# A change to a kernel

A Trainium2 kernel in raw Bass. Each change is traced through the code before it is run; then its result is given, and at the end why.

## The inputs

From the reference program:

~~~python
D_MODEL = 1024
BATCH = 1
SEQ = 1024
DEPTH = 1
DEC_BATCH = 8
DEC_SEQ = 8
PAST_LEN = 4096
PAGE_SIZE = 128
HD = 64
NSA_HEADS = 8
NSA_KV_HEADS = 2
NSA_GROUP = NSA_HEADS // NSA_KV_HEADS
NSA_BLOCK = 64
NSA_TOPN = 16
NSA_WINDOW = 512
NSA_KINDS = 6
DIFF_HEADS = 4
DIFF_VD = 2 * HD
D_FF = 2816
Q_BLOCK = 128
EPS = 1e-6
FORCE_SCORE = 1e4
SPLITS = (NSA_HEADS * HD, NSA_KINDS * NSA_KV_HEADS * HD, 3 * NSA_HEADS,
          DIFF_HEADS * 2 * HD, DIFF_HEADS * 2 * HD, DIFF_HEADS * DIFF_VD, 2 * D_MODEL)
IN_WIDTH = sum(SPLITS)
kernel_name = 'nsa_diffattn_macaron_hybrid_step'
_drawn_inputs = setup_inputs
def setup_inputs(seed: int = 0) -> dict:
    key = jax.random.key(seed)
    k = jax.random.split(key, 40)
    f32 = jnp.float32
    def nrm(i, shape, scale):
        return scale * jax.random.normal(k[i], shape, f32)
    def gain(i, n):
        return 1.0 + 0.05 * jax.random.normal(k[i], (DEPTH, n), f32)
    n_pages = PAST_LEN // PAGE_SIZE
    n_used = DEC_BATCH * n_pages
    n_pool = (5 * n_used + 3) // 4
    page_table = jax.random.permutation(k[3], n_pool)[:n_used].reshape(DEC_BATCH, n_pages).astype(jnp.int32)
    win_buf = min(NSA_WINDOW, PAST_LEN)
    return {
        'x_prompt': nrm(0, (BATCH, SEQ, D_MODEL), 1.0),
        'x_sample': nrm(1, (DEC_BATCH, DEC_SEQ, D_MODEL), 1.0),
        'cache_nsa_kv': nrm(2, (DEPTH, n_pool, PAGE_SIZE, 4, NSA_KV_HEADS, HD), 1.0),
        'cache_diff_kv': nrm(4, (DEPTH, n_pool, PAGE_SIZE, 2, DIFF_HEADS, 2 * HD), 1.0),
        'state_win_kv': nrm(5, (DEPTH, DEC_BATCH, win_buf, 2, NSA_KV_HEADS, HD), 1.0),
        'page_table': page_table,
        'g_ffn1_pre': gain(6, D_MODEL),
        'ffn1_w1': nrm(7, (DEPTH, D_MODEL, D_FF), D_MODEL ** -0.5),
        'ffn1_w3': nrm(8, (DEPTH, D_MODEL, D_FF), D_MODEL ** -0.5),
        'ffn1_w2': nrm(9, (DEPTH, D_FF, D_MODEL), D_FF ** -0.5),
        'g_ffn1_post': gain(10, D_MODEL),
        'g_mix_pre': gain(11, D_MODEL),
        'w_in': nrm(12, (DEPTH, D_MODEL, IN_WIDTH), D_MODEL ** -0.5),
        'cmp_w1': nrm(13, (DEPTH, 2, NSA_BLOCK, HD, HD), (NSA_BLOCK * HD) ** -0.5),
        'cmp_b1': nrm(14, (DEPTH, 2, HD), 0.02),
        'cmp_w2': nrm(15, (DEPTH, 2, HD, HD), HD ** -0.5),
        'lambda_qk': nrm(16, (DEPTH, 4, HD), 0.1),
        'g_diff_subln': gain(17, DIFF_VD),
        'w_up_nsa': nrm(18, (DEPTH, NSA_HEADS * HD, D_MODEL), (NSA_HEADS * HD) ** -0.5),
        'w_up_diff': nrm(19, (DEPTH, DIFF_HEADS * DIFF_VD, D_MODEL), (DIFF_HEADS * DIFF_VD) ** -0.5),
        'w_out': nrm(20, (DEPTH, D_MODEL, D_MODEL), D_MODEL ** -0.5),
        'g_mix_post': gain(21, D_MODEL),
        'g_ffn2_pre': gain(22, D_MODEL),
        'ffn2_w1': nrm(23, (DEPTH, D_MODEL, D_FF), D_MODEL ** -0.5),
        'ffn2_w3': nrm(24, (DEPTH, D_MODEL, D_FF), D_MODEL ** -0.5),
        'ffn2_w2': nrm(25, (DEPTH, D_FF, D_MODEL), D_FF ** -0.5),
        'g_ffn2_post': gain(26, D_MODEL),
    }
def setup_inputs(seed=0):
    import zlib
    import numpy as np
    out = dict(_drawn_inputs(seed))
    spreads = {}
    factors = {'cmp_b1': 8.0, 'g_ffn2_post': 3.533}
    for name, (base, spread) in spreads.items():
        noise = np.random.default_rng([zlib.crc32(name.encode()), seed]).standard_normal(out[name].shape)
        drawn = base * np.exp(spread * noise) if base else spread * noise
        out[name] = __import__('jax').numpy.asarray(drawn.astype(out[name].dtype))
    for name, factor in factors.items():
        out[name] = (out[name] * factor).astype(out[name].dtype)
    return out
~~~

## The kernel

This version passes the check below. Parts that the changes do not touch are left out, as marked.

~~~python
from contextlib import ExitStack
import concourse.bass as bass
from concourse import mybir
F32 = mybir.dt.float32
F32R = mybir.dt.float32r
I32 = mybir.dt.int32
ALU = mybir.AluOpType
ACT = mybir.ActivationFunctionType
AX = mybir.AxisListType.X
P = 128
D = 1024
KD = D // P
# ... lines 13 to 166 left out
def ffn(nc, G, stage, w1, w3, w2, g_pre, g_post):
    rounds = KF // 2
    with ExitStack() as ctx:
# ... lines 170 to 175 left out
        with ExitStack() as inner:
# ... lines 177 to 193 left out
            def piece_source(g, j):
                if j < 4:
                    wt = (w1, w3)[j % 2]
# ... lines 197 to 318 left out
NSA_H, KVH, GRP, HD, DIFF_H = 8, 2, 4, 64, 4
# ... lines 320 to 337 left out
        before = NG_COL // P // 2
# ... lines 339 to 600 left out
                for c in range(2):
                    dve.wait_ge(exped[c], g * U + u + 1)
                dve.reciprocal(inv[:, u % 4, :], total[:, u % 4, :]).then_inc(inverted, 1)
                dve.wait_ge(inverted, g * U + u + 1)
                dve.tensor_scalar(p0, p0, inv[:, u % 4, 0:1], None, ALU.mult).then_inc(scaled, 1)
                dve.tensor_tensor(inv[:, u % 4, 1:2], inv[:, u % 4, 1:2], G.nlam[:], ALU.mult).then_inc(weighed, 1)
                dve.wait_ge(scaled, g * U + u + 1)
                dve.wait_ge(weighed, g * U + u + 1)
                dve.scalar_tensor_tensor(p0, p1, inv[:, u % 4, 1:2], p0, ALU.mult, ALU.add).then_inc(combined, 1)
            with dve.Fori(0, rounds) as g:
                for u in range(U + 1):
                    if u < U:
                        negated_scores(g, u, 0)
                    if u >= 1:
                        combine(g, u - 1)
                    if u < U:
                        negated_scores(g, u, 1)
        @block.scalar
        def _(act):
            def exps(g, u):
                n = (u % TILES + 1) * P
                if u == 0:
                    act.wait_ge(biased[1], g * U)
                    for j in range(2):
                        act.activation(bias[:, j, :], G.causal[:], ACT.Copy, scale=G.slopes[:, bass.ds(g * 2 + j, 1)]).then_inc(bias_made, 1)
                for c in range(2):
                    act.wait_ge(biased[c], g * U + u + 1)
                    act.activation(probs[:, u % 4, c, 0:n], probs[:, u % 4, c, 0:n], ACT.Exp, bias=nmax[:, u % 4, c:c + 1], scale=-1.0,
                                   accum_out=total[:, u % 4, c:c + 1]).then_inc(exped[c], 1)
            def copy_t(g, u):
                n = (u % TILES + 1) * P
                act.wait_ge(t_ready, g * U + u + 1)
                act.wait_ge(pv_done, g * U + max(u - 1, 0))
                act.activation(aT[:, u % 2, 0:n], G.ps[:, 4:6, :].rearrange("p a n -> p (a n)")[:, 0:n], ACT.Copy).then_inc(t_copied, 1)
            def copy_o(g, u):
                i, j = u % TILES, u // TILES
                act.wait_ge(pv_done, g * U + u + 1)
                act.activation(G.od[:, i, bass.ds(g * (2 * VD) + j * VD, VD)], G.ps[:, 6 + u % 2, 0:VD], ACT.Copy).then_inc(o_copied, 1)
            with act.Fori(0, rounds) as g:
                for u in range(U + 3):
                    if 2 <= u < U + 2:
                        copy_t(g, u - 2)
                    if u < U:
                        exps(g, u)
                    if u >= 3:
                        copy_o(g, u - 3)
PAGE = 128
PAGES = 32
BLK = 64
NBLK = 64
N_POOL = 320
def compress(nc, G):
    trio = 3
    chunk = trio * PAGES // 2
    share = chunk // 3
    rounds = (NB + 1) // trio
    npages = trio * PAGES
    with ExitStack() as ctx:
        def sb(name, shape, dt=F32):
            return ctx.enter_context(nc.sbuf_tensor(f"cp_{name}", shape, dt))
        w1 = sb("w1", [P, 2, HD, 2 * HD])
        w2k, w2v, b1 = sb("w2k", [P, 2, KVH, P]), sb("w2v", [P, 2, HD]), sb("b1", [P, 2])
        pages = sb("pages", [P, 2, chunk, 2, KVH, HD])
        hid = sb("hid", [P, 2, npages, KVH])
        sem = sem_maker(nc, ctx, "cp")
        cleared, w1_cleared, weights_in, table_in = sem("cleared"), sem("w1_cleared"), sem("weights_in"), sem("table_in")
        hid_ready, hid_done = sem("hid_ready"), [sem(f"hid_done{kind}") for kind in range(2)]
        page_in = [[sem(f"page_in{c}_{s}") for s in range(3)] for c in range(2)]
        multiplied = [sem(f"multiplied{c}") for c in range(2)]
        c_ready, c_copied = sem("c_ready"), sem("c_copied")
        block = ctx.enter_context(nc.Block())
        unroll = 8
        def load_pages(eng, which, g, c, s):
            eng.wait_ge(table_in, 16)
            eng.wait_ge(multiplied[c], g)
            with eng.Fori(0, share // unroll) as p:
                _, numbers = nc.values_load_multi_w_load_instructions(
                    G.pt[0:1, bass.ds(g * npages + c * chunk + s * share + p * unroll, unroll)], engines=[which], min_val=0, max_val=N_POOL - 1)
                for n, page in enumerate(numbers):
                    eng.dma_start(pages[:, c, bass.ds(p * unroll + (s * share + n), 1), :, :, :].rearrange("t a k h d -> t (a k h d)"),
# ... lines 681 to 689 stand in the diff
            load_pages(pool, mybir.EngineType.Pool, rounds - 1, 0, 2)
            pool.wait_ge(multiplied[1], rounds - 1)
            pool.dma_start(pages[:, 1, share:share + TILES, :, :, :].rearrange("t a k h d -> t a (k h d)"),
                           G.nsa_p[:, 0:2 * P].rearrange("(a t) n -> t a n", t=P)).then_inc(page_in[1][2], 16)
        @block.sync
        def _(sp):
            sp.dma_start(G.pt[:], G.page_table).then_inc(table_in, 16)
            with sp.Fori(0, rounds) as g:
                for c in range(2):
                    load_pages(sp, mybir.EngineType.SP, g, c, 0)
        @block.tensor
        def _(pe):
            def hidden(g, c, last=False):
                for s in range(3):
                    pe.wait_ge(page_in[c][s], g * (16 * share) + (16 * share, 0, 16)[s if last else 0])
                for kind in range(2):
                    pe.wait_ge(hid_done[kind], g * 2 + c)
                    for d in range(HD):
                        mm = pe.matmul(G.ps[:, kind, 0:chunk * KVH], w1[:, kind, d, :], pages[:, c, :, kind, :, d],
                                       start=(d == 0), stop=(d == HD - 1))
                        if d == HD - 1 and kind == 0:
                            mm.then_inc(hid_ready, 1)
                mm.then_inc(multiplied[c], 1)
            def project_blocks(g):
                pe.wait_ge(hid_done[0], g * 2 + 2)
                pe.wait_ge(c_copied, g)
                for half in range(2):
                    keys = G.ps[:, 2, 0:2 * npages].rearrange("d (a b) -> d a b", b=2)[:, :, half]
                    for h in range(KVH):
                        pe.matmul(keys, w2k[:, half, h, :], hid[:, 0, :, h], start=(h == 0), stop=(h == KVH - 1))
                pe.wait_ge(hid_done[1], g * 2 + 2)
                for s in range(trio):
                    for half in range(2):
                        for h in range(KVH):
                            last = pe.matmul(G.ps[half * PAGES:(half + 1) * PAGES, 3, s * P + h * HD:s * P + (h + 1) * HD],
                                             hid[:, 1, s * PAGES:(s + 1) * PAGES, h], w2v[:, half, :], start=True, stop=True)
                last.then_inc(c_ready, 1)
            pe.wait_ge(weights_in, 16 * 12)
            with pe.Fori(0, rounds - 1) as g:
                hidden(g, 0)
                hidden(g, 1)
                project_blocks(g)
            hidden(rounds - 1, 0)
            hidden(rounds - 1, 1, last=True)
            project_blocks(rounds - 1)
        @block.scalar
        def _(act):
            def load(g, c):
                load_pages(act, mybir.EngineType.Activation, g, c, 1)
            load(0, 0)
            act.wait_ge(cleared, 3)
            act.wait_ge(w1_cleared, 1)
            for kind in range(2):
                for half in range(2):
                    part = slice(half * HD, (half + 1) * HD)
                    act.dma_start(w1[part, kind, :, part], G.cmp_w1[kind]).then_inc(weights_in, 16)
                    for h in range(KVH):
                        dst = w2k[part, half, h, h * HD:(h + 1) * HD] if kind == 0 else w2v[part, half, :]
                        if kind == 0 or h == 0:
                            act.dma_start(dst, G.cmp_w2[kind]).then_inc(weights_in, 16)
            for half in range(2):
                act.dma_start(b1[half * HD:(half + 1) * HD, :], G.cmp_b1).then_inc(weights_in, 16)
            def gelu(g, c):
                for kind in range(2):
                    ready, count = ((hid_ready, g * 2 + c + 1), (multiplied[c], g + 1))[kind]
                    act.wait_ge(weights_in, 16 * 12)
                    act.wait_ge(ready, count)
                    act.wait_ge(c_ready, g)
                    act.activation(hid[:, kind, c * chunk:(c + 1) * chunk, :], G.ps[:, kind, 0:chunk * KVH].rearrange("p (a h) -> p a h", h=KVH),
                                   ACT.Gelu_apprx_tanh, bias=b1[:, kind:kind + 1]).then_inc(hid_done[kind], 1)
            load(0, 1)
            with act.Fori(0, rounds - 2) as g:
                for c in range(2):
                    gelu(g, c)
                    load(g + 1, c)
            gelu(rounds - 2, 0)
            load(rounds - 1, 0)
            gelu(rounds - 2, 1)
            for c in range(2):
# ... lines 769 to 775 stand in the diff
                dve.tensor_copy(G.cv[:, bass.ds(g * trio, trio), :], G.ps[0:2 * PAGES, 3, 0:trio * P].rearrange("p (s b) -> p s b", s=trio)
                                ).then_inc(c_copied, 1)
N_TOP = 16
ROWS = KVH * GRP * TS
ROW0 = SEQ
def sample_select(nc, G):
    with ExitStack() as ctx:
        def sb(name, shape, dt=F32):
            return ctx.enter_context(nc.sbuf_tensor(f"ss_{name}", shape, dt))
        q = sb("q", [P, NB, ROWS])
        s, p = sb("s", [ROWS, NB, NBLK]), sb("p", [ROWS, NB, NBLK])
        work, top = sb("work", [ROWS, NB, NBLK + 2]), sb("top", [ROWS, NB, 2, 8])
        least, total = sb("least", [ROWS, NB]), sb("total", [ROWS, NB])
        pT = sb("pT", [NBLK, NB, ROWS])
        sem = sem_maker(nc, ctx, "ss")
        q_cleared, q_in, step, scored, exped = sem("q_cleared"), sem("q_in"), sem("step"), sem("scored"), sem("exped")
        normed, summed, turned, turned_copied, valued = sem("normed"), sem("summed"), sem("turned"), sem("turned_copied"), sem("valued")
        block = ctx.enter_context(nc.Block())
        @block.gpsimd
        def _(pool):
            pool.memset(q[:], 0.0).then_inc(q_cleared, 1)
        @block.sync
        def _(sp):
            sp.wait_ge(q_cleared, 1)
            rows = G.z.rearrange("m p n -> (m p) n")
            for h in range(KVH):
                for g in range(GRP):
                    r = Z_NQ * P + (h * GRP + g) * HD
                    c = (h * GRP + g) * TS
                    sp.dma_start(q[h * HD:(h + 1) * HD, :, c:c + TS],
                                 rows[r:r + HD, ROW0:ROW0 + NS].rearrange("d (b t) -> d b t", t=TS)).then_inc(q_in, 16)
        @block.tensor
        def _(pe):
            pe.wait_ge(step, 1)
            for b in range(NB):
                last = pe.matmul(G.ps[0:ROWS, 0, b * NBLK:(b + 1) * NBLK], q[:, b, :],
                                 G.ckT[:, b, :].rearrange("d (a c) -> d c a", c=2), start=True, stop=True)
            last.then_inc(scored, 1)
            pe.wait_ge(normed, 1)
            pe.matmul(G.ps[0:ROWS, 1, :], G.group_sum[:], p[:].rearrange("r b n -> r (b n)"), start=True, stop=True).then_inc(summed, 1)
            for b in range(NB):
                last = pe.transpose(G.ps[0:NBLK, 2, b * ROWS:(b + 1) * ROWS], p[:, b, :], G.ident[0:ROWS, 0:ROWS])
            last.then_inc(turned, 1)
            pe.wait_ge(turned_copied, 1)
            for b in range(NB):
                last = pe.matmul(G.ps[0:ROWS, 3 + b // 4, (b % 4) * P:(b % 4 + 1) * P], pT[:, b, :], G.cv[:, b, :], start=True, stop=True)
            last.then_inc(valued, 1)
        @block.scalar
        def _(act):
            act.wait_ge(step, 4)
            act.activation(p[:], s[:], ACT.Exp, scale=-1.0).then_inc(exped, 1)
            act.wait_ge(turned, 1)
            act.activation(pT[:].rearrange("n b r -> n (b r)"), G.ps[0:NBLK, 2, :], ACT.Copy).then_inc(turned_copied, 1)
            act.wait_ge(valued, 1)
            for a in range(2):
                act.activation(G.o_cmp[:, 4 * a:4 * a + 4, :].rearrange("r b d -> r (b d)"), G.ps[0:ROWS, 3 + a, :], ACT.Copy)
        @block.vector
        def _(dve):
            n = [0]
            def then(ins):
                n[0] += 1
                ins.then_inc(step, 1)
                dve.wait_ge(step, n[0])
            dve.wait_ge(q_in, 16 * NSA_H)
            then(dve.tensor_scalar(q[:], q[:], -HD ** -0.5, None, ALU.mult))
            dve.wait_ge(scored, 1)
            then(dve.tensor_tensor(s[:], G.ps[0:ROWS, 0, :].rearrange("r (b n) -> r b n", b=NB),
                                   G.bias_cmp[:].rearrange("r (o n) -> r o n", o=1).to_broadcast([ROWS, NB, NBLK]), ALU.add))
            then(dve.tensor_reduce(least[:], s[:], AX, ALU.min))
            then(dve.tensor_tensor(s[:], s[:], least[:].rearrange("r (b o) -> r b o", o=1).to_broadcast([ROWS, NB, NBLK]), ALU.subtract))
            dve.wait_ge(exped, 1)
            then(dve.tensor_reduce(total[:], p[:], AX, ALU.add))
            then(dve.reciprocal(total[:], total[:]))
            dve.tensor_tensor(p[:], p[:], total[:].rearrange("r (b o) -> r b o", o=1).to_broadcast([ROWS, NB, NBLK]), ALU.mult).then_inc(normed, 1)
            dve.wait_ge(summed, 1)
            dve.memset(work[:, :, NBLK:NBLK + 2], -5.0)
            for half in range(2):
                last = dve.tensor_copy(work[:, :, 0:NBLK].rearrange("r b (a c) -> r b a c", c=2)[:, :, :, half],
                                       G.ps[0:ROWS, 1, :].rearrange("r (b c a) -> r b c a", b=NB, c=2)[:, :, half, :])
            then(last)
# ... lines 856 to 879 left out
def sample_attend(nc, G):
# ... lines 881 to 917 left out
        seen = [x for x in order if x < (n, t)]
        return len(seen), sum(1 for x in seen if x[1] % 2 == 0), sum(1 for x in seen if x[1] % 2)
# ... lines 920 to 926 left out
    with ExitStack() as ctx:
# ... lines 928 to 939 left out
        od, on = sb("od", [P, 2, ND, VD]), sb("on", [ROWS, 2, NSUM, KV1])
# ... lines 941 to 948 left out
        cleared, scaled, small_in = sem("cleared"), sem("scaled"), [sem(f"small_in{j}") for j in range(2)]
# ... lines 950 to 965 left out
        def _(sp):
            def small(g, j):
                sp.wait_ge(cleared, 4)
# ... lines 969 to 988 left out
            def round_(g):
                for q in range(2 * QUADS):
                    r = q % RING
                    if not isinstance(g, int):
                        sp.wait_ge(cleared, 4)
# ... lines 994 to 1003 left out
        def _(pool):
            def load(g, q):
                r = q % RING
                if not isinstance(g, int):
                    pool.wait_ge(cleared, 4)
# ... lines 1009 to 1014 left out
            for x in (qd, qn):
                pool.memset(x[:], 0.0).then_inc(cleared, 1)
            pool.memset(new_v[:], 0.0).then_inc(cleared, 1)
            pool.wait_ge(cleared, 3)
            pool.memset(pn[ROWS:P, :, :], 0.0).then_inc(cleared, 1)
            def mask(g, q):
                n = PAGE_STEPS[q]
                m = PAGE_STEPS[q - 2] if q >= 2 else None
                pool.wait_ge(cleared, 4)
# ... lines 1024 to 1990 left out
    on = comp < 2
# ... lines 1992 to 2032 left out
~~~

## The check

Each version is built for the chip and then run in the instruction-level simulator with its race detector on. The run must end, and the outputs must be finite and agree with the reference within bounds. A version can fail by a data race, a semaphore race, a deadlock, NaN or inf, wrong values, a read of memory that it has not written, or a refusal by the build. The simulator fills memory that was never written with NaN and refuses most reads of bytes that still belong to an earlier tile.

## Change 1, to the kernel above

~~~diff
--- before.py
+++ after.py
@@ -681,9 +681,10 @@
                                   G.cache_nsa[bass.ds(page, 1), :, 0:2 * P].rearrange("a t n -> (a t) n")).then_inc(page_in[c][s], 16)
         @block.gpsimd
         def _(pool):
+            pool.memset(w1[HD:P, :, :, 0:HD], 0.0).then_inc(cleared, 1)
+            pool.wait_ge(cleared, 1)
             pool.memset(w2k[:], 0.0).then_inc(cleared, 1)
             pool.memset(w2v[:], 0.0).then_inc(cleared, 1)
-            pool.memset(w1[:, 0, :, :], 0.0).then_inc(cleared, 1)
             with pool.Fori(0, rounds - 1) as g:
                 for c in range(2):
                     load_pages(pool, mybir.EngineType.Pool, g, c, 2)
@@ -769,7 +770,7 @@
                 gelu(rounds - 1, c)
         @block.vector
         def _(dve):
-            dve.memset(w1[:, 1, :, :], 0.0).then_inc(w1_cleared, 1)
+            dve.memset(w1[0:HD, :, :, HD:P], 0.0).then_inc(w1_cleared, 1)
             with dve.Fori(0, rounds) as g:
                 dve.wait_ge(c_ready, g + 1)
                 dve.tensor_copy(G.ckT[:, bass.ds(g * trio, trio), :], G.ps[:, 2, 0:2 * npages].rearrange("p (s b) -> p s b", s=trio))
~~~

### Trace

1. Hunks.
- Hunk 1 (`compress`, GpSimd): adds `pool.memset(w1[HD:P, :, :, 0:HD], 0.0)` with +1 on `cleared`, adds `pool.wait_ge(cleared, 1)`, removes `pool.memset(w1[:, 0, :, :], 0.0)` with its +1. Touches `w1`, `cleared`.
- Hunk 2 (VectorE): `dve.memset(w1[:, 1, :, :])` becomes `dve.memset(w1[0:HD, :, :, HD:P])`, still +1 on `w1_cleared`.

2. Who writes each byte of `w1`? The shape is `[128, 2, 64, 128]` fp32; HD = 64, P = 128. The weight DMAs write `w1[part, kind, :, part]` for kind 0, 1 and half 0, 1:
- half 0: partitions 0-63, columns 0-63
- half 1: partitions 64-127, columns 64-127

The new pool memset covers partitions 64-127, both kinds, all d, columns 0-63. The new DVE memset covers partitions 0-63, both kinds, all d, columns 64-127. Is any block left unwritten for the matmul operand `w1[:, kind, d, :]`? The four quadrants are (low, low) DMA, (high, high) DMA, (high, low) pool, (low, high) DVE, for each kind. All 128 × 128 elements are written for d = 0, d = 31 and d = 63 alike. The off-diagonal blocks hold 0.0 as before, so the product is unchanged.

3. Do writers overlap? The two memsets sit on disjoint partitions. Each is also disjoint in columns from the DMA on its partitions. No byte of `w1` has two writers.

4. Counts on `cleared` in `compress`. Before: `w2k`, `w2v`, `w1` gave 3. After: `w1` gives 1, `w2k` and `w2v` bring it to 3. `act.wait_ge(cleared, 3)` still equals the total, so only all three completions meet it. The `cleared` of `sample_attend` comes from a separate `sem("cleared")` line in that function, with its own counts.

5. The new `pool.wait_ge(cleared, 1)`: can different increments meet it? At that point the only issued incrementer is the `w1` memset. The other two are issued by the same engine after the wait passes, and no other printed line in `compress` increments `cleared`. Value 1 therefore means the `w1` memset has finished. The later increments to 2 and 3 follow the wait in program order. The Trainium skill, "GPSIMD Engine Reference", warns that consecutive Pool instructions are no barrier between Q7 cores; a wait on the producer's semaphore is the ordering it prescribes, and the following memsets touch only `w2k` and `w2v` anyway.

6. Deadlock? The memset before the wait has no wait of its own, so `cleared` reaches 1 unconditionally. Pool then reaches `load_pages`, waiting on `table_in` 16 from the SP DMA and `multiplied[c] >= g`, 0 for g = 0. The removed memset carried no wait. ACT's `load(0, 0)` needs nothing from pool before `act.wait_ge(cleared, 3)`. No cycle arises.

7. Order from memsets to the first PE read. The chain is: pool memset → `cleared` = 3 → `act.wait_ge(cleared, 3)`; DVE memset → `act.wait_ge(w1_cleared, 1)`; then the ACT DMAs → `weights_in` → `pe.wait_ge(weights_in, 16 * 12)`. DMA count: `w1` 4; `w2k` 2 halves × 2 heads = 4; `w2v` 2 (h = 0 only); `b1` 2. The total is 12, which matches 192. Every DMA is issued after both waits, so 192 implies both memsets are complete. In the first trip (g = 0), the looped trips and the final `hidden(rounds - 1, 1, last=True)`, `w1` is only read.

8. Operand legality. Both operands are SBUF, so GpSimd is allowed. The pool start partition is 64 with 64 partitions, and the DVE start is 0 with 64, both on quadrant boundaries. The Trainium skill, "SBUF — State Buffer", says partitions come from dim 0, later dims step along the row, and a step of 32768 elements overflows the 16-bit field. Free steps here: kind 64 × 128 = 8192 (count 2), d 128 (count 64), column 1 (count 64). That is three free dims, within a 4-D layout, with steps below 32768. The highest DVE offset is 8192 + 63 × 128 + 127 = 16383, the row's last element. The start offset 64 × 4 = 256 bytes is fp32-aligned. Each memset writes 8192 elements per partition, the same count as the old ones.

9. Neighbours on VectorE: the next instruction is behind `dve.wait_ge(c_ready, g + 1)` and writes `G.ckT`, not `w1`. No allocation changes size.

10. Weighing. Coverage is complete, counts match, and no writer pair overlaps. The riskiest new access is the PE read of the zero blocks in `w1[:, kind, d, :]`, now split across two engines by partition. It is closed by `act.wait_ge(cleared, 3)` and `act.wait_ge(w1_cleared, 1)`, carried on through `pe.wait_ge(weights_in, 16 * 12)`. The version is expected to pass.

Verdict before the run: it passes the check (chance of passing: 93 in 100).

### Result

The version passed the check.

## Why change 1 passed

A near version failed with a data race:

~~~text
RaceCondition: Serialization hazard (Pool instruction with Q7 core 4 writing SBUF partitions 64-79 then Pool instruction with Q7 core 0 writing SBUF partitions 64-79): the earlier instruction is Pool instruction #50 and engine Pool is only synchronized with Pool instructions through #48 when the current instruction issues; two Q7 cores both reading, or both writing, the same 16 SBUF partitions at the same time can corrupt data and hang the Pool engine (seen on trn2 hardware). Make the Pool engine wait for the earlier instruction's completion before it issues the current one.
Earlier instruction:
[cut]
~~~

From that version to this one:

~~~diff
--- before.py
+++ after.py
@@ -682,7 +682,8 @@
         @block.gpsimd
         def _(pool):
+            pool.memset(w1[HD:P, :, :, 0:HD], 0.0).then_inc(cleared, 1)
+            pool.wait_ge(cleared, 1)
             pool.memset(w2k[:], 0.0).then_inc(cleared, 1)
             pool.memset(w2v[:], 0.0).then_inc(cleared, 1)
-            pool.memset(w1[HD:P, :, :, 0:HD], 0.0).then_inc(cleared, 1)
             with pool.Fori(0, rounds - 1) as g:
                 for c in range(2):
~~~

The fragile place is the Pool queue in `compress`. The deciding rule comes from the message: two Q7 cores writing the same 16 SBUF partitions at once can corrupt data and hang Pool. The Trainium skill, "GPSIMD Engine Reference", adds that consecutive Pool instructions are no barrier between cores.

Cores are counted from the operand's start partition. `pool.memset(w1[HD:P, :, :, 0:HD], 0.0)` starts at 64, so cores 0-3 write partitions 64-127, core 0 taking 64-79. The memsets of `w2k[:]` and `w2v[:]` start at 0, so cores 4-7 write those partitions, core 4 taking 64-79. The clash is by partition, even though the tensors differ.

The near version issued the `w1` memset after `w2k` and `w2v` with no wait. That fits "core 4" then "core 0" on 64-79. Instruction #50 is likely the `w2v` memset; the message is cut before it names the pair.

This version issues the `w1` memset first, and `pool.wait_ge(cleared, 1)` holds Pool until it completes, since it is the only incrementer issued at that point. The `w2k` and `w2v` memsets share one core map and need no wait. The same shared map protected the original kernel, whose `w1[:, 0, :, :]` memset started at 0.

Moving the memset without the wait was not run, nor was a chip.

The trace in hindsight. The outcome was reached without the real risk. Step 5 came closest: it showed that `pool.wait_ge(cleared, 1)` is met only by the `w1` memset's completion. Its close, "touch only `w2k` and `w2v` anyway", is false as a reason: those memsets put core 4 on partitions 64-79, where the `w1` memset puts core 0, and the wait separates them.

Step 10's "riskiest new access is the PE read" is false; the riskiest is the Pool memset starting at partition 64.

The numbers recount correctly: 12 DMAs, 192, offset 16383, 8192 elements per partition, `cleared` totalling 3. No step checked the Pool work before the new memset; the simulator flagged nothing there. The pass settles step 8's legality question for the build.

To carry over. When a change gives a Pool compute instruction a start partition different from its Pool neighbours, map the Q7 cores from each start partition.
